# A change to a kernel

A Trainium2 kernel in raw Bass. Each change is traced through the code before it is run; then its result is given, and at the end why.

## The inputs

From the reference program:

~~~python
D_MODEL = 2048
BATCH = 1
SEQ = 256
DEPTH = 1
MEM_LEN = 256
HEAD_DIM = 128
DIFF_HEADS = 8
DIFF_HALF = HEAD_DIM // 2
DIFF_WIDTH = DIFF_HEADS * HEAD_DIM
MOBA_HEADS = 8
MOBA_WIDTH = MOBA_HEADS * HEAD_DIM
D_MIX = DIFF_WIDTH + MOBA_WIDTH
IN_COLS = 3 * DIFF_WIDTH + 3 * MOBA_WIDTH + D_MIX
MOBA_BLOCK = 256
MOBA_TOPK = 3
MOBA_Q_CHUNK = 32
DENSE_Q_BLOCK = 128
MEM_HEADS = 4
MEM_WIDTH = MEM_HEADS * HEAD_DIM
EPS = 1e-6
SPLITS = [DIFF_WIDTH, 2 * DIFF_WIDTH, 3 * DIFF_WIDTH,
          3 * DIFF_WIDTH + MOBA_WIDTH, 3 * DIFF_WIDTH + 2 * MOBA_WIDTH,
          3 * DIFF_WIDTH + 3 * MOBA_WIDTH]
kernel_name = "hybrid_diffattn_moba_gated_memxattn"
_drawn_inputs = setup_inputs
def setup_inputs(seed: int = 0) -> dict:
    key = jax.random.key(seed)
    ks = jax.random.split(key, 16)
    f32 = jnp.float32
    def w(k, shape, fan_in):
        return jax.random.normal(k, shape, f32) * fan_in ** -0.5
    def gain(k, shape):
        return 1.0 + 0.02 * jax.random.normal(k, shape, f32)
    return {
        "x": jax.random.normal(ks[0], (BATCH, SEQ, D_MODEL), f32),
        "mem": jax.random.normal(ks[1], (BATCH, MEM_LEN, D_MODEL), f32),
        "norm_mix_g": gain(ks[2], (DEPTH, D_MODEL)),
        "w_in": w(ks[3], (DEPTH, D_MODEL, IN_COLS), D_MODEL),
        "lambda_q1": 0.1 * jax.random.normal(ks[4], (DEPTH, DIFF_HALF), f32),
        "lambda_k1": 0.1 * jax.random.normal(ks[5], (DEPTH, DIFF_HALF), f32),
        "lambda_q2": 0.1 * jax.random.normal(ks[6], (DEPTH, DIFF_HALF), f32),
        "lambda_k2": 0.1 * jax.random.normal(ks[7], (DEPTH, DIFF_HALF), f32),
        "subln_g": gain(ks[8], (DEPTH, HEAD_DIM)),
        "w_out": w(ks[9], (DEPTH, D_MIX, D_MODEL), D_MIX),
        "norm_mem_g": gain(ks[10], (DEPTH, D_MODEL)),
        "mem_norm_g": gain(ks[11], (DEPTH, D_MODEL)),
        "w_q_mem": w(ks[12], (DEPTH, D_MODEL, MEM_WIDTH), D_MODEL),
        "w_kv_mem": w(ks[13], (DEPTH, D_MODEL, 2 * MEM_WIDTH), D_MODEL),
        "w_o_mem": w(ks[14], (DEPTH, MEM_WIDTH, D_MODEL), MEM_WIDTH),
        "final_g": gain(ks[15], (D_MODEL,)),
    }
def setup_inputs(seed=0):
    import zlib
    import numpy as np
    out = dict(_drawn_inputs(seed))
    spreads = {}
    factors = {'norm_mix_g': 4.109,
     'lambda_k1': 5.593,
     'lambda_q2': 5.852,
     'subln_g': 8.0,
     'norm_mem_g': 8.0,
     'mem_norm_g': 8.0,
     'final_g': 2.744}
    for name, (base, spread) in spreads.items():
        noise = np.random.default_rng([zlib.crc32(name.encode()), seed]).standard_normal(out[name].shape)
        drawn = base * np.exp(spread * noise) if base else spread * noise
        out[name] = __import__('jax').numpy.asarray(drawn.astype(out[name].dtype))
    for name, factor in factors.items():
        out[name] = (out[name] * factor).astype(out[name].dtype)
    return out
~~~

## The kernel

This version passes the check below. Parts that the changes do not touch are left out, as marked.

~~~python
from contextlib import ExitStack
import concourse.bass as bass
from concourse import mybir
F32 = mybir.dt.float32
F32R = mybir.dt.float32r
I32 = mybir.dt.int32
U16 = mybir.dt.uint16
ACT = mybir.ActivationFunctionType
ALU = mybir.AluOpType
AX = mybir.AxisListType
P = 128
SEQ = 256
DM = 2048
NT = SEQ // P
KO = DM // P
COLS = 512
GK = 4
NG = KO // GK
HEADS = 8
PAIRS = 2 * HEADS // 2
# ... lines 21 to 23 left out
SPLITS = 4
RAW = 8
EPS = 1e-6
# ... lines 27 to 30 left out
RSQRT_SEED = float(0x5F3759DF)
# ... lines 32 to 34 left out
        self.name, self.maps, self.scale, self.first_pair = name, maps, scale, first_pair
# ... lines 36 to 38 left out
TAIL = ([("out", 0, g) for g in range(3)] + [("out", 1, g) for g in range(3)]
        + [("out", 0, 3), ("out", 1, 3)] + [("out", 2, g) for g in range(4)] + [("km", 0, g) for g in range(3)]
        + [("out", 3, g) for g in range(4)] + [("km", 0, 3)] + [("qm", 0, g) for g in range(4)]
        + [("vm", 0, g) for g in range(4)])
WO_HALF0 = 2 * len(TAIL)
TAIL_GROUP0 = PAIRS * 2 * NG
TAIL_HALF0 = 2 * TAIL_GROUP0
STREAM = [(what, n, g, hf) for what, n, g in TAIL for hf in range(2)] + [
    ("wo", n, 0, hf) for n in range(4) for hf in range(2)]
BLOCKS = (("x", 0, 4), ("x", 1, 6), ("x", 2, 4), ("x", 3, 6))
TURNS = (("mem", 0), ("mem", 1), ("mem", 2), ("mem", 3), ("x1", 0), ("x1", 1), ("x1", 2), ("x1", 3))
TURN_SPLIT = ((12, 13), (14, 15), (16, 17), (20, 21), (23, 24), (27, 28), (33, 34), (39, 39))
# ... lines 51 to 60 stand in the diff
P_TURN_AT = (10, 11)
MEM_LOAD_AT = 14
class Slots:
    def __init__(self, values, y, yT_made, yT):
# ... lines 65 to 68 left out
def done_at(what, n, g):
    return TAIL_HALF0 + 2 * (TAIL.index((what, n, g)) + 1)
def wait(engine, semaphore, value):
    if isinstance(value, int) and value <= 0:
        return
    engine.wait_ge(semaphore, value)
def program(nc, x, mem, norm_mix_g, w_in, lambda_q1, lambda_k1, lambda_q2, lambda_k2,
            subln_g, w_out, norm_mem_g, mem_norm_g, w_q_mem, w_kv_mem, w_o_mem, final_g, out):
    with ExitStack() as ctx:
        def sbuf(name, shape, dtype=F32):
            return ctx.enter_context(nc.sbuf_tensor(name, shape, dtype))
        def sem(name):
            return ctx.enter_context(nc.semaphore(name))
        w_raw = sbuf("w_raw", [P, RAW, GK // 2, COLS])
        w_hi = sbuf("w_hi", [P, SPLITS, GK // 2, COLS], F32R)
        w_lo = sbuf("w_lo", [P, SPLITS, GK // 2, COLS], F32R)
# ... lines 85 to 89 left out
        cT_lo = sbuf("cT_lo", [P, GK, SEQ], F32R)
        xs = sbuf("xs", [P, NT, DM])
# ... lines 92 to 109 left out
        final_gs = w_raw[:, 0:2].rearrange("p h k n -> p (h k n)")
# ... lines 111 to 121 left out
        qkT_sb, at = carve(pool, 0, 4, SEQ)
        gate_sb, at = carve(pool, at, NT, 2 * P)
        sig_sb, at = carve(pool, at, NT, 2 * P)
        prob_sb, at = carve(pool, at, 2, 2, SEQ + P)
        y_sb, at = carve(pool, at, NT, 2 * P)
        junk, at = carve(pool, at, COLS)
# ... lines 128 to 132 left out
        qm_sb, at = carve(pool, 0, NT, COLS)
        km_sb, at = carve(pool, at, NT, COLS)
        vm_sb = qm_sb
        qmT_sb, at = carve(pool, at, 4, SEQ)
        kmT_sb, at = carve(pool, at, 4, SEQ)
# ... lines 138 to 141 left out
        pm_sb, at = carve(mem_flat, 0, NT, 4, SEQ)
        pmT_sb, at = carve(mem_flat, at, NT, 4, 2, P)
        pm_planes, _ = carve(pool, 0, NT, 2, COLS)
        pm_planesT, _ = carve(pool, 4 * COLS, NT, 2, COLS)
        result = mems
        prob_planes, at = carve(mem_flat, 0, 2, SEQ + P)
        prob_planes = prob_planes.bitcast(U16)
        probT_planes, at = carve(mem_flat, at, 2, SEQ + P)
        probT_planes = probT_planes.bitcast(U16)
        qk_planes, at = carve(mem_flat, at, NT, COLS)
        qk_planes = qk_planes.bitcast(U16)
        qkT_planes, at = carve(mem_flat, at, NT, COLS)
        qkT_planes = qkT_planes.bitcast(U16)
        y_planes, at = carve(mem_flat, at, NT, 2 * P)
# ... lines 156 to 165 left out
        def columns(start, *shape):
            return carve(small, start, *shape)
        x_sq, at = columns(0, NT)
        x_ms, at = columns(at, NT)
        r_x, at = columns(at, NT)
        neg_r_x, at = columns(at, NT)
# ... lines 172 to 174 left out
        newton, at = columns(at, 4)
        neg_max, at = columns(at, 2, 2, 2)
        exp_sum, at = columns(at, 2, 2, 2)
        inv_sum1, at = columns(at, 2, 2)
        mix, at = columns(at, 2, 2)
        inv_sum0, at = columns(at, 2, 2)
        inv_sq, at = columns(at, 2, 2)
        o_sq, at = columns(at, 2, 2)
        o_ms, at = columns(at, 2, 2)
        r_o, at = columns(at, 2, 2)
        y_scale, at = columns(at, 2, 2)
        lam_dot, at = columns(at, 2)
        lam_exp, at = columns(at, 2)
        neg_lam, at = columns(at, 1)
        mem_sq4, at = columns(at, NT, 4)
        mem_sq, at = columns(at, NT)
        sub_gain, at = columns(at, 1)
        warm, at = columns(at, 1)
        x1_tot, at = columns(at, NT)
        x2_tot, at = columns(at, NT)
        mem_ms, at = columns(at, NT)
        r_mem, at = columns(at, NT)
        x1_sq, at = columns(at, NT, 4)
        x1_ms, at = columns(at, NT)
        r_x1, at = columns(at, NT)
        q_scale, at = columns(at, NT)
        neg_max_m, at = columns(at, NT, 4)
        sum_m, at = columns(at, NT, 4)
        inv_sum_m, at = columns(at, NT, 4)
        x2_sq, at = columns(at, NT, 5)
# ... lines 205 to 210 stand in the diff
        x_loaded = [sem(f"x_loaded{n}") for n in range(len(X_PARTS))]
        mem_loaded = sem("mem_loaded")
        mix_gain_loaded = sem("mix_gain_loaded")
        gains_loaded = sem("gains_loaded")
        warm_ready = sem("warm_ready")
# ... lines 216 to 221 left out
        lo_made = sem("lo_made")
        half_done = sem("half_done")
# ... lines 224 to 282 left out
        r_x1_steps = sem("r_x1_steps")
        q_scale_ready = sem("q_scale_ready")
        qm_ready = sem("qm_ready")
        qmT_made = sem("qmT_made")
# ... lines 287 to 293 stand in the diff
        inv_m_ready = sem("inv_m_ready")
        pm_ready = sem("pm_ready")
        pm_planes_ready = sem("pm_planes_ready")
        pm_turned = [[sem(f"pm_turned{t}{g}") for g in range(2)] for t in range(NT)]
        pmT_ready = sem("pmT_ready")
        omT_made = sem("omT_made")
        omT_hi_ready = sem("omT_hi_ready")
        omT_ready = sem("omT_ready")
        wo_done = sem("wo_done")
# ... lines 303 to 308 stand in the diff
        out_stored = sem("out_stored")
        rows = "(h k p) n -> h p k n"
        in_slabs = w_in[0].rearrange("(h k p) (s c) -> h p k s c", k=GK // 2, p=P, c=HEADS * P)
        tail_groups = {"out": w_out[0].rearrange(rows, k=GK // 2, p=P),
                       "qm": w_q_mem[0].rearrange(rows, k=GK // 2, p=P),
                       "km": w_kv_mem[0].rearrange(rows, k=GK // 2, p=P),
                       "vm": w_kv_mem[0].rearrange(rows, k=GK // 2, p=P),
                       "wo": w_o_mem[0].rearrange(rows, k=GK // 2, p=P)}
# ... lines 317 to 326 left out
        def merged_rows(b):
            source, n = TURNS[b]
            return mems[:, :, n * COLS:(n + 1) * COLS] if source == "mem" else block_planes[b % 2]
        def turn_operands(b, k):
            source, n = TURNS[b]
            rows_k = merged_rows(b)[:, :, k * P:(k + 1) * P]
            if source == "x1":
                his, los, at_k = qm_rows(n, k // 2)
                hi, lo = his[:, at_k + k % 2], los[:, at_k + k % 2]
            else:
                hi, lo = aT_hi[:, GK * n + k], aT_lo[:, GK * n + k]
# ... lines 338 to 343 stand in the diff
            SLABS = {("diff", 0): (0, 1), ("diff", 1): (2, 6), ("moba", 0): (3, 4), ("moba", 1): (5, 7)}
            def load_pair_half(kind, pair, local, n):
                wait(sp, lo_made, PAIR_HALVES * pair + n - RAW + 1)
                for part, slab in enumerate(SLABS[kind.name, n // (2 * NG)]):
                    sp.dma_start(w_raw[:, n % RAW, :, part * 2 * P:(part + 1) * 2 * P],
                                 in_slabs[n % (2 * NG)][:, :, slab, bass.ds(2 * P * local, 2 * P)]
                                 ).then_inc(half_loaded[n % RAW], 16)
            def load_x(n):
                a, b = X_PARTS[n]
                sp.dma_start(xs[:, :, a:b], x_tiles[:, :, a:b]).then_inc(x_loaded[n], 16)
            def turn_probabilities(a, u):
                sp.wait_ge(planes_ready, 2 * a + u + 1)
# ... lines 356 to 358 left out
            def turn_qk(a, t):
                sp.wait_ge(qk_planes_ready, 2 * a + t + 1)
# ... lines 361 to 363 left out
            def turn_y(a):
                sp.wait_ge(y_planes_ready, a + 1)
# ... lines 366 to 377 left out
            for n in range(PAIR_HALVES):
# ... lines 379 to 381 left out
                if n == 5:
# ... lines 383 to 385 left out
                    sp.dma_start(gains[2 * KO:2 * KO + 1, :], subln_g).then_inc(gains_loaded, 16)
                if n == 6:
                    for i, vec in enumerate((lambda_q1, lambda_k1, lambda_q2, lambda_k2)):
                        sp.dma_start(lam_in[:, i], vec[0].partition_broadcast(P)).then_inc(lam_loaded, 16)
# ... lines 390 to 400 left out
            for i, (what, n, g, hf) in enumerate(STREAM):
                first_col = n * COLS + (COLS if what == "vm" else 0)
                sp.wait_ge(lo_made, TAIL_HALF0 + i - RAW + 1)
# ... lines 404 to 408 left out
                for b in range(len(TURNS)):
                    for t in range(NT):
                        if i == TURN_SPLIT[b][t] + 9:
                            sp.wait_ge(turn_planes, NT * b + t + 1)
# ... lines 413 to 416 left out
                for t in range(NT):
                    if i == KM_TURN[t] + 9:
                        sp.wait_ge(km_planes_ready, t + 1)
                        sp.dma_start_transpose(km_planesT[:, t].bitcast(U16).rearrange("p (i q) -> p i q", q=P),
                                               km_planes[:, t].bitcast(U16)).then_inc(km_turned[t], 16)
                if i == PM_TURN_AT:
                    for t in range(NT):
                        for g in range(2):
                            sp.wait_ge(pm_planes_ready, 2 * t + g + 1)
                            sp.dma_start_transpose(pm_planesT[:, t, g].bitcast(U16)
                                                   .rearrange("p (i q) -> p i q", q=P),
                                                   pm_planes[:, t, g].bitcast(U16)).then_inc(pm_turned[t][g], 16)
                if i == MEM_LOAD_AT:
                    sp.wait_ge(probT_ready, 2 * PAIRS)
                    sp.dma_start(mems[:, :, :], mem_tiles).then_inc(mem_loaded, 16)
            sp.wait_ge(lo_made, TAIL_HALF0 + WO_HALF0 + 2)
# ... lines 433 to 443 stand in the diff
            pool_e.memset(ident[:, :], 0.0).then_inc(ident_ready, 1)
            pool_e.memset(warm, 0.0).then_inc(warm_ready, 1)
            pool_e.iota(dist[:, :], pattern=[[1, SEQ]], base=-P, channel_multiplier=-1,
# ... lines 447 to 453 left out
            for h in range(HEADS):
                for kind in range(2):
                    pool_e.memset(slopes[:, kind * HEADS + h:kind * HEADS + h + 1],
# ... lines 457 to 462 stand in the diff
                    pe.wait_ge(first_lo, 1)
                else:
                    wait(pe, lo_made, half + 1)
                for k in range(GK // 2):
                    if first_half and k == 1:
                        pe.wait_ge(lo_made, 1)
                    for t in range(NT):
                        tok = slice(t * P, (t + 1) * P)
                        acc = ps[:, banks[t], :]
                        pe.matmul(acc, hi[:, k0 + k, tok], w_hi[:, slot, k], start=first and k == 0, stop=False)
# ... lines 473 to 475 left out
                m.then_inc(half_done, 1)
# ... lines 477 to 521 left out
            def attend_values(n, a, slots):
                if n == slots.values:
                    pe.wait_ge(v_ready, 2 * a + 2)
                    for u in range(2):
                        pe.wait_ge(probT_ready, 2 * a + u + 1)
                        head = slice(u * P, (u + 1) * P)
# ... lines 528 to 596 left out
            for w, (what, n, g) in enumerate(TAIL):
                if (what, n, g) == ("out", 0, 0):
                    pe.wait_ge(qk_planes_ready, 2 * PAIRS)
                    pe.wait_ge(yT_ready, PAIRS - 1)
                if (what, n, g) == ("out", 1, 0):
                    pe.wait_ge(v_ready, 2 * PAIRS)
# ... lines 603 to 608 left out
                if what == "vm" and g == 0:
                    pe.wait_ge(x1_ready, NT * 4)
                if what == "qm":
                    pe.wait_ge(turn_lo, 2 * (TURNS.index(("x1", g)) + 1))
                for hf in range(2):
                    if (what, n, g, hf) == ("out", 0, 3, 1):
                        pe.wait_ge(yT_ready, PAIRS)
                    if what == "qm":
                        hi, lo, k0 = qm_rows(g, hf)
# ... lines 618 to 623 stand in the diff
                        attend_values(2 * w + hf, PAIRS - 1, LAST)
                    if (what, n, g, hf) == ("vm", 0, 0, 0):
                        transpose_queries()
# ... lines 627 to 639 stand in the diff
                tok = slice(t * P, (t + 1) * P)
                acc = ps[:, bank, 0:width]
                before = [b for _, _, b in WO_PIECES[0]]
                if t == 1 and bank in before:
                    pe.wait_ge(x2_ready, before.index(bank) + 1)
                if piece == 0:
                    pe.wait_ge(omT_hi_ready, t + 1)
                def split_rows(h):
                    half = 2 * (col // COLS) + h // 2
                    cols = slice(col % COLS, col % COLS + width)
                    if half < SPLITS:
                        return wo_hi[:, half, h % 2, cols], wo_lo[:, half, h % 2, cols]
                    return w_hi[:, half % SPLITS, h % 2, cols], w_lo[:, half % SPLITS, h % 2, cols]
                for h in range(4):
                    if t == 0 and h % 2 == 0:
                        pe.wait_ge(lo_made, TAIL_HALF0 + WO_HALF0 + 2 * piece + h // 2 + 1)
                    hi, lo = split_rows(h)
                    pe.matmul(acc, cT_hi[:, h, tok], hi, start=h == 0, stop=False)
                    pe.matmul(acc, cT_hi[:, h, tok], lo, start=False, stop=False)
                if piece == 0:
                    pe.wait_ge(omT_ready, t + 1)
# ... lines 661 to 667 stand in the diff
                project_output(0, piece)
            for piece in range(len(WO_PIECES[1])):
                project_output(1, piece)
        @block.scalar
        def _(act):
            def split_hi(half, i, turn, tail=False):
                act.wait_ge(half_loaded[i % RAW], 32 * (turn + i // RAW + 1))
                raw = w_raw[:, i % RAW]
                if tail and i in range(WO_HALF0, WO_HALF0 + SPLITS):
                    act.activation(wo_hi[:, i - WO_HALF0], raw, ACT.Copy).then_inc(hi_made, 1)
                    return
                behind = 2 * SPLITS if tail and i >= WO_HALF0 else SPLITS
                wait(act, half_done, half - behind + 1)
                if isinstance(half, int) and half == 0:
                    act.activation(w_hi[:, 0, 0], raw[:, 0], ACT.Copy).then_inc(first_hi, 1)
                    act.activation(w_hi[:, 0, 1], raw[:, 1], ACT.Copy).then_inc(hi_made, 1)
                    return
                act.activation(w_hi[:, i % SPLITS], raw, ACT.Copy).then_inc(hi_made, 1)
            def block_hi_bank(b, i):
# ... lines 687 to 689 left out
                for k in (2 * i, 2 * i + 1):
                    into = cT_hi[:, k] if source == "x1" else aT_hi[:, GK * n + k]
                    gain = first_gain + GK * n + k
                    m = act.activation(into, ps[:, bank + i, (k % 2) * SEQ:(k % 2 + 1) * SEQ], ACT.Identity,
                                       scale=gainsT[:, gain:gain + 1])
                m.then_inc(block_hi, 1)
            def split_turn(b, t):
                source, n = TURNS[b]
                cols = slice(n * COLS, (n + 1) * COLS)
                if source == "mem":
                    if b == 0 and t == 0:
                        act.wait_ge(mem_loaded, 16)
                    act.activation(junk[:, :], mems[:, t, cols], ACT.Square,
                                   accum_out=mem_sq4[:, t, n:n + 1]).then_inc(mem_summed, 1)
# ... lines 704 to 715 left out
            def turn_out_hi(b):
                source, n = TURNS[b]
                act.wait_ge(turn_merged, NT * (b + 1))
                if source == "x1" and n >= 2:
                    act.wait_ge(half_done, done_at("out", 3, 3))
                for k in range(GK):
                    rows_k, hi, _, gain = turn_operands(b, k)
# ... lines 723 to 725 left out
            def chunk_b_out(a, t):
                gate = ps[:, 2 + t, 2 * P:4 * P]
                act.activation(sig_sb[:, t], gate, ACT.Exp, scale=neg_r_x[:, t:t + 1])
                act.activation(gate_sb[:, t], gate, ACT.Identity, scale=r_x[:, t:t + 1]).then_inc(gate_ready, 1)
# ... lines 730 to 779 left out
            def exponentials(a, u, kind):
                act.wait_ge(max_ready, 2 * a + u + 1)
                for c in range(kind.maps):
                    for t in (1, 0):
                        cols = slice(0, SEQ) if t == 1 else slice(SEQ, SEQ + P)
                        m = act.activation(prob_sb[:, u, c, cols], prob_sb[:, u, c, cols], ACT.Exp,
                                           bias=neg_max[:, u, t, c:c + 1], accum_out=exp_sum[:, c, u, t:t + 1])
# ... lines 787 to 835 left out
            act.wait_ge(warm_ready, 1)
            act.activation(warm, warm, ACT.Exp).then_inc(warm_ready, 1)
# ... lines 838 to 845 left out
            for n in range(PAIR_HALVES):
# ... lines 847 to 853 left out
                if n in (4, 5):
                    act.activation(junk_row, xs[:, n - 4, :], ACT.Square,
                                   accum_out=x_sq[:, n - 4:n - 3]).then_inc(x_summed, 1)
# ... lines 857 to 867 left out
            for i in range(2 * len(TAIL)):
# ... lines 869 to 884 left out
                if i in (31, 35, 36, 41):
                    n = {31: 0, 35: 1, 36: 2, 41: 3}[i]
                    act.wait_ge(x1_ready, NT * (n + 1))
                    for t in range(NT):
                        m = act.activation(junk[:, :], xs[:, t, n * COLS:(n + 1) * COLS], ACT.Square,
                                           accum_out=x1_sq[:, t, n:n + 1])
                        m.then_inc(x1_summed, 1)
                        act.wait_ge(x1_summed, NT * n + t + 1)
                if i == 48:
                    act.wait_ge(half_done, done_at("qm", 0, 3))
                    act.wait_ge(q_scale_ready, 1)
                    act.wait_ge(km_turned[1], 16)
                    act.activation(qm_sb[:, 1], ps[:, 7, :], ACT.Identity, scale=q_scale[:, 1:2]
                                   ).then_inc(qm_ready, 1)
                if i == 49:
                    act.wait_ge(qmT_made, 1)
                    act.activation(qmT_sb[:, 0:2].rearrange("p h s -> p (h s)"), ps[:, 4, :], ACT.Copy
                                   ).then_inc(qmT_ready, 1)
                if i == 41:
                    act.wait_ge(half_done, done_at("km", 0, 3))
# ... lines 905 to 911 stand in the diff
                            m = act.activation(pm_sb[:, t, h],
                                               ps[:, (4, 0)[t] + h // 2, (h % 2) * SEQ:(h % 2 + 1) * SEQ],
                                               ACT.Exp, bias=neg_max_m[:, t, h:h + 1], accum_out=sum_m[:, t, h:h + 1])
                        m.then_inc(exp_m_ready, 1)
# ... lines 916 to 944 stand in the diff
        def _(dve):
            def split_lo(half, i, tail=False):
                over_yT = tail and i in range(WO_HALF0, WO_HALF0 + SPLITS)
                hi = wo_hi[:, i - WO_HALF0] if over_yT else w_hi[:, i % SPLITS]
                lo = wo_lo[:, i - WO_HALF0] if over_yT else w_lo[:, i % SPLITS]
                if isinstance(half, int) and half == 0:
                    dve.wait_ge(first_hi, 1)
                    dve.tensor_tensor(lo[:, 0], w_raw[:, 0, 0], hi[:, 0].bitcast(F32), ALU.subtract
                                      ).then_inc(first_lo, 1)
                    dve.wait_ge(hi_made, 1)
                    dve.tensor_tensor(lo[:, 1], w_raw[:, 0, 1], hi[:, 1].bitcast(F32), ALU.subtract
                                      ).then_inc(lo_made, 1)
                    return
                dve.wait_ge(hi_made, half + 1)
                dve.tensor_tensor(lo, w_raw[:, i % RAW], hi.bitcast(F32), ALU.subtract).then_inc(lo_made, 1)
            def block_lo_bank(b, i):
# ... lines 961 to 963 left out
                for k in (2 * i, 2 * i + 1):
                    hi, lo = (cT_hi[:, k], cT_lo[:, k]) if source == "x1" else \
# ... lines 966 to 977 left out
            def turn_out_lo(b):
                first = 2 * b
                for k in range(GK):
                    rows_k, hi, lo, gain = turn_operands(b, k)
# ... lines 982 to 986 left out
            def rsqrt(y, a, scratch, steps, done):
                dve.tensor_scalar(y.bitcast(I32), a.bitcast(I32), -0.5, RSQRT_SEED, ALU.mult, ALU.add
                                  ).then_inc(steps, 1)
                for i in range(3):
                    dve.wait_ge(steps, done + 3 * i + 1)
                    dve.scalar_tensor_tensor(scratch, a, -0.5, y, ALU.mult, ALU.mult).then_inc(steps, 1)
                    dve.wait_ge(steps, done + 3 * i + 2)
                    dve.tensor_tensor(scratch, scratch, y, ALU.mult).then_inc(steps, 1)
                    dve.wait_ge(steps, done + 3 * i + 3)
                    dve.scalar_tensor_tensor(y, scratch, 1.5, y, ALU.add, ALU.mult).then_inc(steps, 1)
                dve.wait_ge(steps, done + RSQRT_STEPS)
            def silu_piece(a, i):
                t, half = i // 2, slice((i % 2) * P, (i % 2 + 1) * P)
                dve.wait_ge(gate_ready, 2 * a + t + 1)
                s, gate = sig_sb[:, t, half], gate_sb[:, t, half]
                dve.tensor_scalar(s, s, 1.0, None, ALU.add).then_inc(silu_steps, 1)
                dve.wait_ge(silu_steps, 12 * a + 3 * i + 1)
                dve.reciprocal(s, s).then_inc(silu_steps, 1)
                dve.wait_ge(silu_steps, 12 * a + 3 * i + 2)
                dve.tensor_tensor(gate, gate, s, ALU.mult).then_inc(silu_steps, 1)
            def attend_scores(n, a, kind):
# ... lines 1008 to 1018 left out
                if n in (14, 15):
# ... lines 1020 to 1025 left out
                    for t, cols, d in ((0, slice(SEQ, SEQ + P), slice(P, SEQ)), (1, slice(0, SEQ), slice(0, SEQ))):
                        bias = alibi[:, u, d].unsqueeze(1).to_broadcast([P, kind.maps, cols.stop - cols.start])
                        dve.scalar_tensor_tensor(prob_sb[:, u, 0:kind.maps, cols], banks[:, :, cols], r[:, t:t + 1],
                                                 bias, ALU.mult, ALU.add).then_inc(logits_ready, 1)
                    dve.wait_ge(logits_ready, 6 * a + 3 * u + 1)
                    dve.scalar_tensor_tensor(tile0, banks[:, :, SEQ + P:2 * SEQ], r[:, 0:1], tile0,
                                             ALU.mult, ALU.add).then_inc(logits_ready, 1)
# ... lines 1033 to 1037 left out
            def attend_values(n, a, kind, slots):
# ... lines 1039 to 1075 left out
                if n == slots.y:
                    dve.wait_ge(pv_made, 2 * a + 2)
                    dve.wait_ge(silu_steps, 12 * a + 12)
                    for u in range(2):
                        for t in range(NT):
                            head = slice(u * P, (u + 1) * P)
# ... lines 1082 to 1085 left out
                if n == slots.yT:
                    gain = sub_gain[:, 0:1] if kind.diff else 1.0
                    yT = yT_sb if slots.yT_made is None else ps[:, 6, :].rearrange("p (u s) -> p u s", s=SEQ)
                    hi = yT_hi[:, bass.ds(2 * a, 2), :]
                    lo = yT_lo[:, bass.ds(2 * a, 2), :]
# ... lines 1091 to 1098 left out
            def split_memory_probabilities(t):
                dve.wait_ge(exp_m_ready, t + 1)
                dve.reciprocal(inv_sum_m[:, t], sum_m[:, t]).then_inc(inv_m_ready, 1)
                dve.wait_ge(inv_m_ready, t + 1)
                dve.tensor_tensor(pm_sb[:, t], pm_sb[:, t], inv_sum_m[:, t].unsqueeze(2).to_broadcast([P, 4, SEQ]),
                                  ALU.mult).then_inc(pm_ready, 1)
                dve.wait_ge(pm_ready, t + 1)
                for g in range(2):
                    rows_g = pm_sb[:, t, 2 * g:2 * g + 2].rearrange("p h k -> p (h k)")
                    dve.tensor_copy(pm_planes[:, t, g].bitcast(U16).rearrange("p (h c) -> p h c", h=2),
                                    rows_g.bitcast(U16).rearrange("p (c h) -> p h c", h=2)
                                    ).then_inc(pm_planes_ready, 1)
            def merge_memory_probabilities(t):
                for g in range(2):
                    dve.wait_ge(pm_turned[t][g], 16)
                    into = pmT_sb[:, t, 2 * g:2 * g + 2].rearrange("p h b q -> p (h b q)")
                    dve.tensor_copy(into.bitcast(U16).rearrange("p (i q h) -> p h i q", q=P, h=2),
                                    pm_planesT[:, t, g].bitcast(U16).rearrange("p (h i q) -> p h i q", h=2, q=P)
                                    ).then_inc(pmT_ready, 1)
# ... lines 1118 to 1131 left out
            for n in range(PAIR_HALVES):
# ... lines 1133 to 1142 left out
                if n == 6:
# ... lines 1144 to 1146 left out
                    for kind in (DIFF, MOBA):
                        dve.tensor_scalar(r_q[kind.name], r_x, kind.scale, None, ALU.mult).then_inc(r_q_ready, 1)
                    dve.tensor_scalar(neg_r_x, r_x, -1.0, None, ALU.mult).then_inc(r_x_ready, 1)
# ... lines 1150 to 1162 left out
                if n == 11:
# ... lines 1164 to 1166 left out
                    dve.tensor_scalar(neg_lam, neg_lam, -LAM_INIT, None, ALU.add).then_inc(lam_ready, 1)
# ... lines 1168 to 1175 left out
            for i in range(2 * len(TAIL)):
# ... lines 1177 to 1184 left out
                if i in (14, 16, 24, 38):
                    n = {14: 0, 16: 1, 24: 2, 38: 3}[i]
                    dve.wait_ge(half_done, done_at("out", n, 3))
                    for t in range(NT):
                        cols = slice(n * COLS, (n + 1) * COLS)
                        dve.tensor_tensor(xs[:, t, cols], xs[:, t, cols], ps[:, 2 * (n % 2) + t, :], ALU.add
                                          ).then_inc(x1_ready, 1)
                if i == 36:
                    dve.wait_ge(mem_summed, 8)
                    dve.tensor_reduce(mem_sq, mem_sq4, axis=AX.X, op=ALU.add).then_inc(r_mem_steps, 1)
                    dve.wait_ge(r_mem_steps, 1)
                    row_rms(mem_sq, mem_ms, r_mem, r_mem_steps, 1)
                if i == 44:
                    dve.wait_ge(x1_summed, 4 * NT)
                    dve.tensor_reduce(x1_tot, x1_sq, axis=AX.X, op=ALU.add).then_inc(r_x1_steps, 1)
                    dve.wait_ge(r_x1_steps, 1)
                    row_rms(x1_tot, x1_ms, r_x1, r_x1_steps, 1)
                    dve.tensor_scalar(q_scale, r_x1, HEAD_SCALE, None, ALU.mult).then_inc(q_scale_ready, 1)
                    dve.wait_ge(q_scale_ready, 1)
                if i == 48:
                    dve.wait_ge(half_done, done_at("qm", 0, 3))
                    dve.tensor_scalar(qm_sb[:, 0], ps[:, 6, :], q_scale[:, 0:1], None, ALU.mult).then_inc(qm_ready, 1)
# ... lines 1207 to 1209 left out
                if i == 41:
                    dve.wait_ge(half_done, done_at("km", 0, 3))
                    dve.tensor_scalar(km_sb[:, 0], ps[:, 4, :], r_mem[:, 0:1], None, ALU.mult).then_inc(km_ready, 1)
                if i == 47:
                    for t in range(NT):
                        dve.wait_ge(km_turned[t], 16)
                        dve.tensor_copy(kmT_sb[:, :, t * P:(t + 1) * P].bitcast(U16)
# ... lines 1217 to 1242 stand in the diff
                    split_lo(TAIL_HALF0 + i, i, True)
            for i in range(WO_HALF0 + SPLITS + 2, WO_HALF0 + 2 * SPLITS):
                split_lo(TAIL_HALF0 + i, i, True)
            dve.wait_ge(final_g_loaded, 16)
            pieces = 0
            for t in range(NT):
                column = slice(t, t + 1)
                last = len(WO_PIECES[t]) - 1
                for n, (col, width, bank) in enumerate(WO_PIECES[t]):
                    pieces += 1
                    dve.wait_ge(wo_done, pieces)
                    cols = slice(col, col + width)
# ... lines 1255 to 1289 stand in the diff
    import numpy as np
    import concourse.bacc as bacc
    from concourse.bass_utils import run_bass_kernel_spmd as run
    nc = bacc.Bacc("TRN2", target_bir_lowering=False, num_devices=1)
# ... lines 1294 to 1302 left out
~~~

## The check

Each version is built for the chip and then run in the instruction-level simulator with its race detector on. The run must end, and the outputs must be finite and agree with the reference within bounds. A version can fail by a data race, a semaphore race, a deadlock, NaN or inf, wrong values, a read of memory that it has not written, or a refusal by the build. The simulator fills memory that was never written with NaN and refuses most reads of bytes that still belong to an earlier tile.

## Change 1, to the kernel above

~~~diff
--- before.py
+++ after.py
@@ -51,10 +51,14 @@
 TURN_MERGE = (15, 18, 20, 26, 27, 31, 36, 42)
 TURN_OUT = (19, 22, 25, 29, 30, 32, 40, 43)
 KM_TURN = (44, 45)
-PM_TURN_AT = 62
+PM_TURN_AT = 60
 WO_PIECES = (((0, 512, 2), (512, 512, 3), (1024, 512, 4), (1536, 512, 5)),
              ((0, 512, 0), (512, 512, 1), (1024, 512, 6), (1536, 256, 7), (1792, 256, 2)))
 X_PARTS = ((0, 256), (256, 512), (512, 1024), (1024, 1536), (1536, 2048))
+LAST_PIECE = (1, len(WO_PIECES[1]) - 1)
+OUT_DVE = (slice(0, 256), slice(256, 768))
+OUT_ACT = (slice(768, 1280), slice(1280, WO_PIECES[1][-1][0]))
+OUT_LAST = slice(WO_PIECES[1][-1][0], DM)
 WARM_UP = (5, 4, 2)
 QK_TURN_AT = 1
 Y_TURN_AT = 6
@@ -205,6 +209,8 @@
         x2_base, at = columns(at, NT)
         x2_ms, at = columns(at, NT)
         x2_half, at = columns(at, NT)
+        x2_base_half, at = columns(at, NT)
+        x2_root, at = columns(at, NT)
         r_x2, at = columns(at, NT)
         assert at <= 160
         ps = ctx.enter_context(nc.psum_tensor("ps", [P, 8, COLS], F32))
@@ -287,7 +293,8 @@
         qmT_ready = sem("qmT_ready")
         km_ready = sem("km_ready")
         kmT_ready = sem("kmT_ready")
-        vm_ready = sem("vm_ready")
+        vm_ready = [sem("vm_ready_dve"), sem("vm_ready_act")]
+        vm_first_done = sem("vm_first_done")
         scores_m_made = sem("scores_m_made")
         max_m_ready = sem("max_m_ready")
         exp_m_ready = sem("exp_m_ready")
@@ -303,6 +310,8 @@
         x2_ready = sem("x2_ready")
         x2_summed = sem("x2_summed")
         x2_gained = sem("x2_gained")
+        x2_last_summed = sem("x2_last_summed")
+        x2_root_ready = sem("x2_root_ready")
         r_x2_steps = sem("r_x2_steps")
         r_x2_ready = sem("r_x2_ready")
         out_ready = [sem("out_ready_dve"), sem("out_ready_act")]
@@ -338,6 +347,8 @@
             gain = {"x1": KO, "mem": 2 * KO}[source] + GK * n + k
             by_tile = "p (t q) -> p t q"
             return rows_k, hi.rearrange(by_tile, q=P), lo.rearrange(by_tile, q=P), gainsT[:, gain:gain + 1]
+        def omT_banks(t):
+            return ps[:, 4:8, 0:P] if t == 0 else ps[:, 1, :].rearrange("p (h q) -> p h q", q=P)
         block = ctx.enter_context(nc.Block())
         @block.sync
         def _(sp):
@@ -433,11 +444,11 @@
             sp.dma_start(final_gs, final_g.partition_broadcast(P)).then_inc(final_g_loaded, 16)
             sp.wait_ge(out_ready[0], 1)
             sp.dma_start(out_tiles[:, 0, :], result[:, 0, :]).then_inc(out_stored, 16)
-            for i, (q, engine) in enumerate(((0, 0), (2, 1), (1, 0), (3, 1))):
-                sp.wait_ge(out_ready[engine], (2, 1, 3, 2)[i])
-                cols = slice(q * COLS, (q + 1) * COLS)
+            for cols, engine, count in ((OUT_DVE[0], 0, 2), (OUT_ACT[0], 1, 1), (OUT_DVE[1], 0, 3),
+                                        (OUT_ACT[1], 1, 2), (OUT_LAST, 0, 4)):
+                sp.wait_ge(out_ready[engine], count)
                 sp.dma_start(out_tiles[:, 1, cols], result[:, 1, cols]).then_inc(out_stored, 16)
-            sp.wait_ge(out_stored, 16 * 5)
+            sp.wait_ge(out_stored, 16 * 6)
         CONSTS = 2 + 2 * HEADS
         @block.gpsimd
         def _(pool_e):
@@ -457,6 +468,16 @@
                                   2.0 ** (-8.0 * (h + 1) / HEADS)).then_inc(consts_ready, 1)
         @block.tensor
         def _(pe):
+            def last_values_half(half, slot, hi, lo, k0):
+                pe.wait_ge(lo_made, half + 1)
+                for t in range(NT):
+                    tok = slice(t * P, (t + 1) * P)
+                    acc = ps[:, 2 + t, :]
+                    for k in range(GK // 2):
+                        pe.matmul(acc, hi[:, k0 + k, tok], w_hi[:, slot, k], start=False, stop=False)
+                        pe.matmul(acc, hi[:, k0 + k, tok], w_lo[:, slot, k], start=False, stop=False)
+                        m = pe.matmul(acc, lo[:, k0 + k, tok], w_hi[:, slot, k], start=False, stop=k == GK // 2 - 1)
+                    m.then_inc((vm_first_done, half_done)[t], 1)
             def half_group(half, slot, banks, hi, lo, k0, first, last):
                 first_half = isinstance(half, int) and half == 0
                 if first_half:
@@ -618,6 +639,9 @@
                     else:
                         hi, lo = operand[what]
                         k0 = g * GK + hf * (GK // 2)
+                    if (what, g, hf) == ("vm", NG - 1, 1):
+                        last_values_half(TAIL_HALF0 + 2 * w + hf, (2 * w + hf) % SPLITS, hi, lo, k0)
+                        continue
                     half_group(TAIL_HALF0 + 2 * w + hf, (2 * w + hf) % SPLITS, banks_of[what, n], hi, lo, k0,
                                g == 0 and hf == 0, g == NG - 1 and hf == 1)
                     if 2 * w + hf <= 9:
@@ -627,13 +651,19 @@
                     if (what, n, g, hf) == ("vm", 0, 0, 1):
                         memory_scores()
             def memory_output(t):
-                for h in range(4):
-                    if h % 2 == 0:
-                        pe.wait_ge(pmT_ready, 2 * t + h // 2 + 1)
-                    head = slice(h * P, (h + 1) * P)
+                pe.wait_ge(pmT_ready, 2 * t + 2)
+                if t == 0:
                     for kb in range(2):
-                        m = pe.matmul(ps[:, t, head], vm_sb[:, kb, head], pmT_sb[:, t, h, kb],
-                                      start=kb == 0, stop=kb == 1)
+                        pe.wait_ge(vm_ready[kb], 1)
+                        for h in range(4):
+                            m = pe.matmul(ps[:, 4 + h, 0:P], vm_sb[:, kb, h * P:(h + 1) * P], pmT_sb[:, 0, h, kb],
+                                          start=kb == 0, stop=kb == 1)
+                else:
+                    for h in range(4):
+                        head = slice(h * P, (h + 1) * P)
+                        for kb in range(2):
+                            m = pe.matmul(ps[:, 1, head], vm_sb[:, kb, head], pmT_sb[:, 1, h, kb],
+                                          start=kb == 0, stop=kb == 1)
                 m.then_inc(omT_made, 1)
             def project_output(t, piece):
                 col, width, bank = WO_PIECES[t][piece]
@@ -661,7 +691,6 @@
                 for h in range(4):
                     m = pe.matmul(acc, cT_lo[:, h, tok], split_rows(h)[0], start=False, stop=h == 3)
                 m.then_inc(wo_done, 1)
-            pe.wait_ge(vm_ready, NT)
             for t in range(NT):
                 memory_output(t)
             for piece in range(len(WO_PIECES[0])):
@@ -905,7 +934,7 @@
                     act.wait_ge(r_mem_steps, 2 + RSQRT_STEPS)
                     act.activation(km_sb[:, 1], ps[:, 5, :], ACT.Identity, scale=r_mem[:, 1:2]
                                    ).then_inc(km_ready, 1)
-                if i == 52:
+                if i == 51:
                     for t in range(NT):
                         act.wait_ge(max_m_ready, t + 1)
                         for h in range(4):
@@ -916,29 +945,34 @@
             for i in range(WO_HALF0 + 2, WO_HALF0 + SPLITS):
                 split_hi(TAIL_HALF0 + i, i, 2 * PAIRS, True)
             act.wait_ge(half_done, done_at("vm", 0, 3))
-            act.wait_ge(pmT_ready, 2)
-            act.activation(vm_sb[:, 1], ps[:, 3, :], ACT.Identity, scale=r_mem[:, 1:2]).then_inc(vm_ready, 1)
+            act.activation(vm_sb[:, 1], ps[:, 3, :], ACT.Identity, scale=r_mem[:, 1:2]).then_inc(vm_ready[1], 1)
             split_hi(TAIL_HALF0 + WO_HALF0 + SPLITS, WO_HALF0 + SPLITS, 2 * PAIRS, True)
-            split_hi(TAIL_HALF0 + WO_HALF0 + SPLITS + 1, WO_HALF0 + SPLITS + 1, 2 * PAIRS, True)
             for t in range(NT):
                 act.wait_ge(omT_made, t + 1)
                 act.activation(cT_hi[:, :, t * P:(t + 1) * P],
-                               ps[:, t, :].rearrange("p (h q) -> p h q", q=P), ACT.Copy
-                               ).then_inc(omT_hi_ready, 1)
-                i = WO_HALF0 + SPLITS + 2 + t
-                split_hi(TAIL_HALF0 + i, i, 2 * PAIRS, True)
+                               omT_banks(t), ACT.Copy).then_inc(omT_hi_ready, 1)
+                for i in ((1, 2), (3,))[t]:
+                    split_hi(TAIL_HALF0 + WO_HALF0 + SPLITS + i, WO_HALF0 + SPLITS + i, 2 * PAIRS, True)
+            act.wait_ge(warm_ready, 2)
+            act.activation(warm, warm, ACT.Sqrt).then_inc(warm_ready, 1)
             pieces = 0
             for t in range(NT):
+                column = slice(t, t + 1)
                 for n, (col, width, _) in enumerate(WO_PIECES[t]):
+                    if (t, n) == LAST_PIECE:
+                        act.wait_ge(x2_last_summed, 1)
+                        continue
                     pieces += 1
                     act.wait_ge(x2_ready, pieces)
                     act.activation(junk[:, 0:width], xs[:, t, col:col + width], ACT.Square,
                                    accum_out=x2_sq[:, t, n:n + 1]).then_inc(x2_summed, 1)
                     act.wait_ge(x2_summed, pieces)
+                act.wait_ge(r_x2_steps, 6 * t + 2)
+                act.activation(x2_root[:, column], x2_sq[:, t, n:n + 1], ACT.Sqrt, scale=1.0 / DM,
+                               bias=x2_base[:, column]).then_inc(x2_root_ready, 1)
             act.wait_ge(x2_gained, pieces)
             act.wait_ge(r_x2_ready, NT)
-            for q in (2, 3):
-                cols = slice(q * COLS, (q + 1) * COLS)
+            for cols in OUT_ACT:
                 act.activation(result[:, 1, cols], result[:, 1, cols], ACT.Identity,
                                scale=r_x2[:, 1:2]).then_inc(out_ready[1], 1)
         @block.vector
@@ -1217,26 +1251,25 @@
                                         .rearrange("p i (q h) -> p h i q", h=2),
                                         km_planesT[:, t].bitcast(U16).rearrange("p (h i q) -> p h i q", h=2, q=P)
                                         ).then_inc(kmT_ready, 1)
-                if i == 52:
-                    for t in range(NT):
-                        split_memory_probabilities(t)
                 if i == 51:
                     for t in range(NT):
                         dve.wait_ge(scores_m_made, t + 1)
                         banks = ps[:, (4, 0)[t]:(4, 0)[t] + 2, :].rearrange("p b (h k) -> p (b h) k", k=SEQ)
                         dve.tensor_reduce(neg_max_m[:, t], banks, axis=AX.X, op=ALU.max, negate=True
                                           ).then_inc(max_m_ready, 1)
-            merge_memory_probabilities(0)
+                    for t in range(NT):
+                        split_memory_probabilities(t)
+                if i in (54, 55):
+                    merge_memory_probabilities(i - 54)
+            dve.wait_ge(vm_first_done, 1)
+            dve.tensor_scalar(vm_sb[:, 0], ps[:, 2, :], r_mem[:, 0:1], None, ALU.mult).then_inc(vm_ready[0], 1)
             split_lo(TAIL_HALF0 + WO_HALF0 + 2, WO_HALF0 + 2, True)
-            dve.wait_ge(half_done, done_at("vm", 0, 3))
-            dve.tensor_scalar(vm_sb[:, 0], ps[:, 2, :], r_mem[:, 0:1], None, ALU.mult).then_inc(vm_ready, 1)
-            merge_memory_probabilities(1)
             split_lo(TAIL_HALF0 + WO_HALF0 + 3, WO_HALF0 + 3, True)
             split_lo(TAIL_HALF0 + WO_HALF0 + SPLITS, WO_HALF0 + SPLITS, True)
             for t in range(NT):
                 dve.wait_ge(omT_hi_ready, t + 1)
                 tok = slice(t * P, (t + 1) * P)
-                dve.tensor_tensor(cT_lo[:, :, tok], ps[:, t, :].rearrange("p (h q) -> p h q", q=P),
+                dve.tensor_tensor(cT_lo[:, :, tok], omT_banks(t),
                                   cT_hi[:, :, tok].bitcast(F32), ALU.subtract).then_inc(omT_ready, 1)
                 if t == 0:
                     i = WO_HALF0 + SPLITS + 1
@@ -1255,35 +1288,43 @@
                     dve.tensor_tensor(xs[:, t, cols], xs[:, t, cols], ps[:, bank, 0:width], ALU.add
                                       ).then_inc(x2_ready, 1)
                     dve.wait_ge(x2_ready, pieces)
+                    if (t, n) == LAST_PIECE:
+                        dve.scalar_tensor_tensor(result[:, t, cols], xs[:, t, cols], 1.0, xs[:, t, cols],
+                                                 ALU.mult, ALU.mult, accum_out=x2_sq[:, t, n:n + 1]
+                                                 ).then_inc(x2_last_summed, 1)
+                        continue
                     dve.tensor_tensor(result[:, t, cols], xs[:, t, cols], final_gs[:, cols], ALU.mult
                                       ).then_inc(x2_gained, 1)
                     if n == last - 1:
                         dve.wait_ge(x2_summed, pieces)
                         dve.tensor_reduce(x2_tot[:, column], x2_sq[:, t, 0:last], axis=AX.X, op=ALU.add
                                           ).then_inc(r_x2_steps, 1)
-                        dve.wait_ge(r_x2_steps, 9 * t + 1)
+                        dve.wait_ge(r_x2_steps, 6 * t + 1)
                         dve.tensor_scalar(x2_base[:, column], x2_tot[:, column], 1.0 / DM, EPS, ALU.mult, ALU.add
                                           ).then_inc(r_x2_steps, 1)
-                a, half, y, s = x2_ms[:, column], x2_half[:, column], r_x2[:, column], newton[:, column]
-                dve.wait_ge(r_x2_steps, 9 * t + 2)
-                dve.wait_ge(x2_summed, pieces)
-                dve.tensor_scalar(a, x2_sq[:, t, last:last + 1], 1.0 / DM, x2_base[:, column], ALU.mult, ALU.add
-                                  ).then_inc(r_x2_steps, 1)
-                dve.wait_ge(r_x2_steps, 9 * t + 3)
-                dve.tensor_scalar(half, a, -0.5, None, ALU.mult)
-                dve.tensor_scalar(y.bitcast(I32), a.bitcast(I32), -0.5, RSQRT_SEED, ALU.mult, ALU.add
-                                  ).then_inc(r_x2_steps, 1)
-                for i in range(3):
-                    dve.wait_ge(r_x2_steps, 9 * t + 4 + 2 * i)
-                    dve.scalar_tensor_tensor(s, half, y, y, ALU.mult, ALU.mult).then_inc(r_x2_steps, 1)
-                    dve.wait_ge(r_x2_steps, 9 * t + 5 + 2 * i)
-                    dve.scalar_tensor_tensor(y, s, 1.5, y, ALU.add, ALU.mult
-                                             ).then_inc(r_x2_steps if i < 2 else r_x2_ready, 1)
+                        dve.tensor_scalar(x2_base_half[:, column], x2_tot[:, column], -0.5 / DM, -0.5 * EPS,
+                                          ALU.mult, ALU.add).then_inc(r_x2_steps, 1)
+                half, y, s = x2_half[:, column], r_x2[:, column], newton[:, column]
+                dve.wait_ge(r_x2_steps, 6 * t + 3)
+                if (t, last) == LAST_PIECE:
+                    dve.wait_ge(x2_last_summed, 1)
+                else:
+                    dve.wait_ge(x2_summed, pieces)
+                dve.tensor_scalar(half, x2_sq[:, t, last:last + 1], -0.5 / DM, x2_base_half[:, column],
+                                  ALU.mult, ALU.add).then_inc(r_x2_steps, 1)
+                dve.wait_ge(x2_root_ready, t + 1)
+                dve.reciprocal(y, x2_root[:, column]).then_inc(r_x2_steps, 1)
+                dve.wait_ge(r_x2_steps, 6 * t + 5)
+                dve.scalar_tensor_tensor(s, half, y, y, ALU.mult, ALU.mult).then_inc(r_x2_steps, 1)
+                dve.wait_ge(r_x2_steps, 6 * t + 6)
+                dve.scalar_tensor_tensor(y, s, 1.5, y, ALU.add, ALU.mult).then_inc(r_x2_ready, 1)
                 dve.wait_ge(r_x2_ready, t + 1)
-                dve.wait_ge(x2_gained, pieces)
-                for cols in (slice(0, DM),) if t == 0 else (slice(0, COLS), slice(COLS, 2 * COLS)):
+                dve.wait_ge(x2_gained, pieces - t)
+                for cols in (slice(0, DM),) if t == 0 else OUT_DVE:
                     dve.tensor_scalar(result[:, t, cols], result[:, t, cols], y, None, ALU.mult
                                       ).then_inc(out_ready[0], 1)
+            dve.scalar_tensor_tensor(result[:, 1, OUT_LAST], xs[:, 1, OUT_LAST], r_x2[:, 1:2], final_gs[:, OUT_LAST],
+                                     ALU.mult, ALU.mult).then_inc(out_ready[0], 1)
 _INS = ["x", "mem", "norm_mix_g", "w_in", "lambda_q1", "lambda_k1", "lambda_q2", "lambda_k2",
         "subln_g", "w_out", "norm_mem_g", "mem_norm_g", "w_q_mem", "w_kv_mem", "w_o_mem", "final_g"]
 def kernel(**inputs):
~~~

### Trace

1. The hunks, in order.
- Constants: `PM_TURN_AT` 62 to 60; new `LAST_PIECE` = (1, 4), `OUT_DVE` 0:256 and 256:768, `OUT_ACT` 768:1280 and 1280:1792, `OUT_LAST` 1792:2048.
- Small columns: `x2_base_half`, `x2_root`, two each, under `assert at <= 160`.
- Semaphores: `vm_ready` becomes a pair; new `vm_first_done`, `x2_last_summed`, `x2_root_ready`.
- `omT_banks(t)`: banks 4 to 7 columns 0:128 for t = 0, bank 1 for t = 1.
- SP: five stores of tile 1, total 16 * 6.
- PE: `last_values_half`, the `continue`, `memory_output`, removal of `pe.wait_ge(vm_ready, NT)`.
- ACT: exponentials at i = 51, `vm_sb[:, 1]`, split order, Sqrt warm-up, last piece skipped, roots.
- DVE: probabilities at 51, merges at 54 and 55, `vm_sb[:, 0]`, final normalisation.

2. Indices of the tail. TAIL has 3+3+2+4+3+4+1+4+4 = 28 groups, so `WO_HALF0` = 56. qm is w = 20..23 (halves 40..47), vm is w = 24..27 (halves 48..55). The "wo" entries are i = 56..63. `PM_TURN_AT` = 60 is in STREAM.

3. Small columns. Do they exceed 160? Printed list: x_sq..neg_r_x 8; newton 4; neg_max 8, exp_sum 8; inv_sum1 4, mix 4, inv_sum0 4, inv_sq 4, o_sq 4, o_ms 4, r_o 4, y_scale 4 (32); lam_dot 2, lam_exp 2, neg_lam 1; mem_sq4 8, mem_sq 2; sub_gain 1, warm 1; x1_tot, x2_tot, mem_ms, r_mem 8; x1_sq 8; x1_ms, r_x1, q_scale 6; neg_max_m, sum_m, inv_sum_m 24; x2_sq 10; x2_base, x2_ms, x2_half, two new, r_x2 12. Sum: 8+4+16+32+5+10+2+8+8+6+24+10+12 = 145. Three left-out lines (172 to 174) hold r_q for two kinds and perhaps more, about 4. Total about 149, within 160.

4. PM turn on SP. At i = 60 SP waits `lo_made` >= TAIL_HALF0 + 53, then `pm_planes_ready` up to 4. The planes come from DVE at i = 51, before its `split_lo` of 51 or later. They need `exp_m_ready`, which needs ACT at i = 51, `max_m_ready`, and `scores_m_made` from `memory_scores()` after half 49. The merge runs at i = 54 and 55, waiting `pm_turned`, which SP issues at i = 60. SP reaches i = 60 once `lo_made` reaches TAIL_HALF0 + 60 - 8 + 1 = 53 beyond, that is splits 0..52 done.
 DVE at i = 54 has completed splits through 53, whichever side of the call the split lies on: the `split_lo` line is after the merge in the loop body, so i = 53 is done. Count 54 >= 53, satisfied. Entry 60 itself precedes the turn by at most a load on slot 60 % 8 = 4, whose previous content is half 52. No cycle. If SP's PM turn precedes or follows load i = 60, it is the same wait.

5. DVE at i = 51 blocks on `scores_m_made`. PE issues that after half 49 and needs `lo_made` through 49 plus kmT, qmT; DVE has split through 50. ACT at i = 51 waits `max_m_ready`; DVE at 51 needs ACT's hi only through 50 before. Then DVE waits `exp_m_ready` with ACT issuing it at its own 51. ACT's `split_hi` of 51 may come before or after; it needs `half_done` for half 47, independent of DVE's 51. No cycle.
 `pm_planes` is in `pool` columns 0..2047, shared with qm_sb and km_sb: qm_sb is columns 0:1024, km_sb 1024:2048. These are dead once the queries and keys were transposed; `transpose_queries()` ran at half 48 before scores. `pm_planesT` is at 2048..4095, over qmT_sb and kmT_sb, which `memory_scores` reads; the turn waits planes after exp_m, after scores. Ordered.

6. vm_sb aliases qm_sb, columns 0:1024, which `pm_planes[:, 0]` (columns 0:1024) occupies. Thus `vm_sb[:, 0]` covers 0:512 = pm_planes[0][0], `vm_sb[:, 1]` covers 512:1024 = pm_planes[0][1]. Old ACT write waited `pmT_ready` >= 2, which implies both transposes of t = 0 had read their planes. The new ACT line drops this wait. Is it closed elsewhere? ACT waits `half_done` for done_at("vm",0,3), needing half 55. `last_values_half` waits `lo_made` >= half + 1, half = TAIL_HALF0 + 55. DVE's split 55 comes after merge_memory_probabilities(1) at i = 55, itself after the merge at i = 54, provided `split_lo` follows the merge. The printed tail of the loop body is `split_lo(TAIL_HALF0 + i, i, True)`, directly after the new lines. The merges waited `pm_turned[0][0..1]` and `pm_turned[1][..]` at 16, so the DMA reads ended. Chain: DMA done, DVE merge, split_lo 55, PE, half_done, ACT. The removed wait is covered.
 DVE's own write of `vm_sb[:, 0]` follows program order plus the DVE's wait on pm_turned. Closed too.

7. 28 groups mean `done_at("vm", 0, 3)` is TAIL_HALF0 + 56. With the `continue`, half 55 increments `half_done` only in t = 1, once, so the count stays. `m` of t = 0 increments `vm_first_done` only. ACT reads bank 3 after half_done; DVE reads bank 2 after vm_first_done while PE writes bank 3: different banks. The half's matmuls each keep start=False, and bank 2 groups began at half 48 via banks_of, whose printed lines are absent; DVE and ACT formerly read banks 2 and 3, consistent. Besides the `half_group` call, the `continue` skips only lines keyed to `<= 9`, LAST, and ("vm",0,0,*), for which 55 does not apply unless LAST runs late; such hooks are tied to early halves.
 Does PE completing t = 1 imply w_raw and w_hi reuse is safe? For w_hi, in-order matmuls, yes; w_raw reuse rests on `lo_made`.

8. `memory_output(0)`: banks 4..7, columns 0:128, start on kb = 0 and accumulation on kb = 1, with four groups in four separate banks. Interleaving is harmless as each bank holds one group. Who last read banks 4 to 7? Scores t = 0 in banks 4, 5 were read by ACT's Exp; PE waits `pmT_ready` >= 2, which follows exp. Banks 6, 7 held qm, and bank 4 the qmT; read by DVE and ACT at 48, 49 before scores. qmT transposes in unseen banks were all consumed before scores. Closed by pmT_ready.
 Bank 1 for t = 1: scores t = 1 in banks 0, 1, read by Exp before `pmT_ready` >= 4.

9. `vm_ready[kb]` waits for t = 0; t = 1 follows in program order. cT_hi overwrite by ACT after `omT_made`: prior cT use is qm's x1 operand, finished long before. vm_sb write by ACT and DVE precedes.

10. Project pieces: WO_PIECES[0] banks 2, 3, 4, 5. Bank 2 and 3 reads by vm copies: vm_ready waited by PE. Banks 4 and 5 hold omT t = 0, read by ACT (cT_hi) and DVE (cT_lo). Piece 0 for t = 0 waits `omT_ready` >= 1 before its lo pass, so piece 2 (bank 4) comes after. For t = 1: pieces use banks 0, 1, 6, 7, 2; bank 1 is released by omT_ready >= 2, waited in piece 0; banks 6, 7 by omT_ready >= 1. Bank 2 waits x2_ready >= 1. All ordered.

11. ACT split order: 56..59 to wo_hi, 60 after vm, then t = 0 handles 61, 62, t = 1 handles 63. Split 60's guard with behind 8 asks half_done >= half - 7 = TAIL_HALF0 + 53; split 63 asks 56. DVE's order: 58, 59, 60, omT t = 0, 61, t = 1, then 62, 63. `dve.wait_ge(hi_made, half + 1)` for 61 follows ACT's t = 0 block, which needs omT_made 1 only. ACT's 62 needs no DVE split from 58 on. DVE for t = 1 needs ACT's omT_hi 2, after ACT 62 and omT_made 2. No cycle.
 wo_hi/wo_lo lie over yT, done earlier. DVE's write of vm 0 before split 58: fine. PE's half 55 needs lo_made TAIL_HALF0 + 56, all available before DVE blocks on `vm_first_done`; the left-out ordering of splits 56, 57 keeps its old place in the loop.
 `split_lo` for 56, 57 was printed neither before nor now; the loop `for i in range(2 * len(TAIL))` hides where they sit, possibly as `i` hooks at 54 and 55, so `hi_made` ordering remains as it was.

12. ACT Sqrt warm-up: `warm` was 0 then Exp gave 1; wait `warm_ready` >= 2 orders it. Sqrt(1) = 1. Later ACT Square and Identity are filler in sets. ACT has no Exp after it.

13. x2 tail. For t = 0: pieces n = 0..3, last = 3. At n = 2 DVE does tot (6t+1), base (2), base_half (3): the two increments on the same engine; ACT waits r_x2_steps >= 6t + 2. Can base_half's increment meet that wait before base completes? Both come from one FIFO engine, in order; DVE instructions end in order. Step counts: half makes 4, reciprocal 5, s 6, per t six. t = 1: 6*1 + 1 = 7. Matches. The final y increments r_x2_ready.
 `dve.wait_ge(r_x2_steps, 6t + 5)` covers reciprocal and half.
 ACT for t = 0: x2_sq[0, 3] in its own accumulator, waited x2_summed 4. `n` after the loop is 3; bias x2_base is a [P,1] pointer. Root = sqrt(sq/DM + base). For t = 1, n = 4: ACT waits x2_last_summed from DVE's accum. r_x2_steps >= 8 for base. Correct.
 Could ACT at t = 1 see r_x2_steps >= 8 early? t = 0 ends at 6, so 8 needs base. Good.

14. x2_gained: pieces on ACT ends at 8 (9 less the continue); gained total is 8. DVE pieces is 9 at the end, `pieces - t` = 8; for t = 0, 4 - 0 = 4. x2_summed at t = 1, n = 3: pieces 8, ACT's eighth. tot over 0:last = 4 columns. Newton: half = -0.5*(sq/DM + base), y(1.5 + half y y): right.

15. Last piece squares are dumped into result[:, 1, 1792:2048], then overwritten by xs * r_x2 * final_gs after r_x2_ready; same engine WAW, with waits on x2_root_ready between. `result` aliases mems, dead and overlapping pm_sb and pmT_sb: result[:, 1] starts at column 2048 of mem_flat; pm_sb spans 0:2048, pmT 2048:4096. pmT reads by PE end before wo_done. OUT_LAST cols 1792 covers x2 add, ordered by wait x2_ready 9.

16. Output counts: engine 0 gets 1 (t = 0), 2, 3, 4; engine 1 gets 1, 2. SP order matches. Column cover 0:256, 768:1280, 256:768, 1280:1792, 1792:2048 is complete. out_stored is 1 + 5 = 6.

17. Weighing. Every removed wait has a chain in the new code. The riskiest new access is ACT's `vm_sb[:, 1]` write over `pm_planes`, closed by `split_lo` of half 55 following both merges. The left-out hooks around i = 54 and 55 leave a small residue. The forecast is a pass.

Verdict before the run: it passes the check (chance of passing: 80 in 100).

### Result

The version failed with a data race.

~~~text
RaceCondition: Single-core race (core 0)
WRITE(pool) without proper synchronization with prior op READ(pool) that updates pm_turned01 to 16, but this WRITE only waited on pm_turned01 >= 0. The prior op is SDMA packets on HWDGE queue of SP (qSPDynamicHW) engines 0,1,2,3,4,5,6,7,8,9,10,11,12,13,14,15 (#449 on engine 0).
Prior Instruction I-883 :  SP DmaTransposeAnt wait:S[pm_planes_ready]>=2 out=[dt.uint16@pool_set+5120:[[9216, 128], [128, 8], [1, 128]]] in=[dt.uint16@pool_set+1024:[[9216, 128], [1, 1024]]] tile_src_rows=16 tile_src_cols=128  update:S[pm_turned01]+=16
Current Instruction I-3665 : ACT Activation wait:S[half_done]>=184 out=[dt.float32@pool_set+512:[[4608, 128], [1, 512]]] in=[dt.float32@ps_set+1536:[[4096, 128], [1, 512]], 0, dt.float32@small_set+88:[[160, 128], [1, 1]], 0] func=ActivationFunctionType.Identity  update:S[vm_ready_act]++1
~~~

## Trying a fix

Prior line: SP's transpose I-883 reads pool from uint16 1024, that is `pm_planes[:, 0, 1]`, float columns 512:1024. Current line: ACT's I-3665 writes `vm_sb[:, 1]` at float 512, having waited for `half_done` >= 184 = 128 + 56. The change dropped `act.wait_ge(pmT_ready, 2)`. Step 6 replaced it by a `split_lo` placed after both merges, but that printed call belongs to the later `if t == 0:` block with `i = WO_HALF0 + SPLITS + 1`. The loop's own call is left out; since splits 58 and 59 directly follow the loop, it likely runs two halves ahead, so split 55 precedes the merge at 54. Thus half 55 proves nothing about the transpose. ACT must wait for it; `pmT_ready` >= 2 proves both tile-0 transposes. DVE's `vm_sb[:, 0]` already follows its merges, so needs nothing.

~~~diff
--- before.py
+++ after.py
@@ -946,4 +946,5 @@
                 split_hi(TAIL_HALF0 + i, i, 2 * PAIRS, True)
             act.wait_ge(half_done, done_at("vm", 0, 3))
+            act.wait_ge(pmT_ready, 2)
             act.activation(vm_sb[:, 1], ps[:, 3, :], ACT.Identity, scale=r_mem[:, 1:2]).then_inc(vm_ready[1], 1)
             split_hi(TAIL_HALF0 + WO_HALF0 + SPLITS, WO_HALF0 + SPLITS, 2 * PAIRS, True)
~~~

DVE's first two merges wait for `pm_turned[0][0]` and `pm_turned[0][1]` at 16 before raising `pmT_ready`, so the write follows both reads. The merges need the SP turn at 60, whose `lo_made` bound covers splits through 52, and no ACT work behind the new wait, so no cycle appears. No count or space changes. A second fault in the new normalisation tail could still show, but its step counts and column ranges agree. Chance of passing: 88 in 100.

The patched version passed the check.

The run confirms that the restored wait orders ACT's write after the transpose's read; the patched version was not run on a chip. This cures the fault and gives up only the freedom of the ACT copy, and of the ACT work behind it, to start before both tile-0 merges end. `act.wait_ge(pm_turned[0][1], 16)` would be a narrower wait, since the copy overwrites only `pm_planes[:, 0, 1]`; it was not run. The lead of two remains a guess at left-out lines. In DVE the `vm_sb[:, 0]` copy stands between the loop and split 58.

## Why change 1 failed

The rule, one of code and message, is that a new write must be ordered after the earlier reads of its bytes. Here the reader is a DMA and the writer is ACT, so that order needs a wait chain. Before the change, the wait for both tile-0 merges gave the ACT copy that chain. Each merge first waits for the full 16 of its transpose, and the Trainium skill's DMA page says that the full 16 means the data has landed. On a chip the copy could overwrite probabilities still being transposed, so a run is open to wrong values; not run.

The trace in hindsight. Step 6 saw the dropped wait and the overlap, then closed them with "The printed tail of the loop body is `split_lo(TAIL_HALF0 + i, i, True)`, directly after the new lines." The diff's context and the indentation were enough to refute this.

Step 4 uses the same false placement; its wait is still met if splits run ahead. Step 5 counts without a lead too: under a lead of two, "DVE at 51 needs ACT's hi only through 50 before" is too low, though the patched version ran without a deadlock there. Step 11 noticed that the splits of halves 56 and 57 sit inside the 56-trip loop, but did not carry that lead back to half 55. Step 17 then rested the riskiest access on this one chain, and its "Every removed wait has a chain in the new code" is false for the dropped `act.wait_ge(pmT_ready, 2)`.

To carry over. When a change drops a wait that guarded aliased bytes, rebuild the chain from the last reader's completion to the new write. Check by loop range and indentation that each link really follows that completion, especially where weight splits run ahead of the loop index.
